# A change to a kernel

A Trainium2 kernel in Tile. Each change is traced through the code before it is run; then its result is given, and at the end why.

## The inputs

From the reference program:

~~~python
D_MODEL = 1024
BATCH = 1
SEQ = 512
DEPTH = 2
CHUNK = 64
Q_BLOCK = 128
PLE_DIM = 256
RMS_EPS = 1e-6
SB_HEADS = 8
SB_HEAD_DIM = 64
SB_WIDTH = SB_HEADS * SB_HEAD_DIM
DA_HEADS = 4
DA_HEAD_DIM = 64
DA_V_DIM = 2 * DA_HEAD_DIM
DA_QK_WIDTH = DA_HEADS * 2 * DA_HEAD_DIM
DA_WIDTH = DA_HEADS * DA_V_DIM
ROPE_THETA = 500000.0
ROPE_DIM = DA_HEAD_DIM // 4
N_GROUPS = 4
EXPERTS_PER_GROUP = 8
N_EXPERTS = N_GROUPS * EXPERTS_PER_GROUP
TOP_K = 2
EXPERT_HIDDEN = 256
MOE_BLOCK = 256
IN_SIZES = (SB_WIDTH, SB_WIDTH, SB_WIDTH, DA_QK_WIDTH, DA_QK_WIDTH, DA_WIDTH, D_MODEL, D_MODEL)
IN_WIDTH = sum(IN_SIZES)
IN_OFFSETS = tuple(int(o) for o in np.cumsum(IN_SIZES)[:-1])
DEPTH_2 = 1
HEAD_DIM = 64
SCALE = HEAD_DIM ** -0.5
NEG_INF = -1e30
EPS = 1e-6
A_GROUPS = ((128, 1), (512, 4), (2048, 16))
A_HEADS_PER_GROUP = 4
A_HEADS = A_HEADS_PER_GROUP * len(A_GROUPS)
A_WIDTH = A_HEADS * HEAD_DIM
A_OUT = A_HEADS_PER_GROUP * HEAD_DIM
LRU_WIDTH = D_MODEL // 2
LRU_C = 8.0
def setup_inputs(seed=0):
    out = dict(first_inputs(seed))
    for name, value in second_inputs(seed + 1).items():
        if name != "x":
            out[name + "_2"] = value
    return out
def setup_inputs(seed=0):
    import zlib
    import numpy as np
    out = dict(_drawn_inputs(seed))
    spreads = {}
    factors = {'b_router_group': 3.354,
     'g_ple': 14.838,
     'lru_ba_2': 42.466,
     'lru_bx_2': 8.0,
     'b_router_expert': 2.726}
    for name, (base, spread) in spreads.items():
        noise = np.random.default_rng([zlib.crc32(name.encode()), seed]).standard_normal(out[name].shape)
        drawn = base * np.exp(spread * noise) if base else spread * noise
        out[name] = jnp.asarray(drawn.astype(out[name].dtype))
    for name, factor in factors.items():
        out[name] = (out[name] * factor).astype(out[name].dtype)
    return out
~~~

## The kernel

This version passes the check below. Parts that the changes do not touch are left out, as marked.

~~~python
import math
from contextlib import ExitStack
import numpy as np
import concourse.bass as bass
import concourse.tile as tile
from concourse import mybir
from concourse.bass import ds
F32 = mybir.dt.float32
F32R = mybir.dt.float32r
BF16 = mybir.dt.bfloat16
I32 = mybir.dt.int32
AF = mybir.ActivationFunctionType
OP = mybir.AluOpType
AX = mybir.AxisListType
PSUM = bass.MemoryType.PSUM
S, D = 512, 1024
EPS = 1e-6
NEG = -1e30
MAGIC = 12582912.0
EARLY = dict(then=0, rope=-30, cut=20, norm=0, trans=0, route=0, fold=0, y=0, gather=0, hs=0, dma=0)
RAW, WHL, NWU = 4, 6, 5
HT = 4
LM, LH, LF = 1, 1, 3
GAT = (-25, -24, -23, -22, -9, -15, -13, -11, -9)
BAT = (-7, -5)
CAT = (40, 2)
ROPE_FREQ = (1.0, 0.1939227432012558, 0.03760603070259094, 0.007292664609849453, 0.0014142135623842478,
             0.00027424818836152554, 5.3182957344688475e-05, 1.0313385246263351e-05)
ROPE_SWAP = [(i + 8) % 16 if i < 16 else i for i in range(32)]
CONST = {}
def _const_array():
    cols = []
    pos = 0
    def put(name, a):
        nonlocal pos
        a = np.asarray(a, np.float32)
        cols.append(a)
        CONST[name] = (pos, a.shape[1])
        pos += a.shape[1]
# ... lines 40 to 46 left out
    put("iota", np.tile(np.arange(256), (128, 1)))
    put("slot", i[:, None] + 128 * np.arange(18)[None, :])
    put("down4", np.tile([4, 3, 2, 1], (128, 1)))
    put("down8", np.tile(np.arange(8, 0, -1), (128, 1)))
    put("d64", np.tile(1984 - 64 * np.arange(32), (128, 1)))
    put("e64", np.tile(64 * np.arange(32), (128, 1)))
# ... lines 53 to 63 left out
def _bucket(d):
    if d < 16:
        return max(d, 0)
    big = np.log(np.float32(d) / np.float32(16)) / np.float32(math.log(2048 / 16)) * np.float32(16)
    return min(16 + int(big), 31)
REL = {}
def _rel_array():
    cols = []
    pos = 0
    for name, n, top, ok, mul in (("c", 639, 511, lambda d: d >= 0, 1), ("a0", 383, 255, lambda d: 0 <= d <= 128, 1),
                                  ("a1", 255, 127, lambda d: d >= 0, 4),
                                  ("a2", 255, 127, lambda d: d >= 0 and d % 4 == 0, 4)):
        a = np.zeros((33, n), np.float32)
        for j in range(n):
            d = top - j
            a[_bucket(d * mul) if ok(d) else 32, j] = 1.0
        cols.append(a)
        REL[name] = (pos, n)
        pos += n
    return np.ascontiguousarray(np.concatenate(cols, 1))
CONST_ARRAY = _const_array()
REL_ARRAY = _rel_array()
class Kern:
    def __init__(self, ctx, tc, A, out, dbg=None, stop=None):
        self.tc, self.nc, self.A, self.out = tc, tc.nc, A, out
        self.dbg, self.stop = dbg or {}, stop
        self.n = 0
        self.const = ctx.enter_context(tc.tile_pool(name="const", bufs=1))
        self.sb = ctx.enter_context(tc.tile_pool(name="sb", bufs=1))
        self.ps = ctx.enter_context(tc.tile_pool(name="ps", bufs=1, space=PSUM))
        self.dr = ctx.enter_context(tc.tile_pool(name="dr", bufs=1, space=bass.MemoryType.DRAM))
        self.ph = None
        ctx.callback(lambda: self.ph.close())
        self.phase("mix")
    PHASES = {"mix": dict(tmp=7, g=4, f16=2, reset=1), "moe": dict(y=1, gs=2, g=4, X=2, hid=2, wu=NWU)}
    def phase(self, name):
        if self.ph is not None:
            self.ph.close()
        self.ph = ExitStack()
        self.n += 1
        self.phsb = self.ph.enter_context(self.tc.tile_pool(name=f"{name}{self.n}", bufs=1, reuse_waits="tile"))
        self.phbufs = dict(self.PHASES[name])
    def ring(self, tag, shape, dt):
        return self.t(tag, shape, dt, bufs={"raw": RAW, "wh": WHL}[tag])
    def t(self, tag, shape, dt=F32, bufs=None):
        self.n += 1
        if tag in self.phbufs:
            return self.phsb.tile(shape, dt, tag=tag, name=f"{tag}_{self.n}", bufs=self.phbufs[tag])
        return self.sb.tile(shape, dt, tag=tag, name=f"{tag}_{self.n}", bufs=bufs)
    BUFS = {"q": 12, "o": 8}
    def F4(self, shape, dt=F32, tag="tmp"):
        return self.t(tag, shape, dt, bufs=self.BUFS.get(tag))
    def small(self, shape, dt=F32):
        return self.t("small", shape, dt, bufs=16)
    def pst(self, tag, shape, bufs):
        self.n += 1
        return self.ps.tile(shape, F32, tag=tag, name=f"{tag}_{self.n}", bufs=bufs)
    def mmps(self, shape):
        return self.pst("mm", shape, 2)
    def cst(self, shape, dt=F32, name=None):
        self.n += 1
        return self.const.tile(shape, dt, name=f"c_{name or ''}{self.n}")
    def consts(self):
        nc = self.nc
        keep = CONST["keep"][1]
        c = self.cst([128, keep], name="all")
        nc.sync.dma_start(c, self.A["const"][:, 0:keep])
        self.c = {k: c[:, a:a + w] for k, (a, w) in CONST.items() if a < keep}
        self.ident = self.c["ident"]
# ... lines 133 to 145 left out
        self.before = self.cst([128, 128], BF16, name="before")
        nc.vector.tensor_copy(self.before, c["before"])
        self.onesb = self.cst([128, 128], BF16, name="onesb")
        nc.vector.tensor_scalar(self.onesb, c["nones"], -1.0, None, op0=OP.mult)
    def rope_tables(self):
# ... lines 151 to 157 left out
        self.trig = self.dr.tile([128, 2, S], F32, name="trig")
        cs = self.F4([128, 2, S])
# ... lines 160 to 178 left out
    def copyH(self, o, i, eng, scale=1.0):
        nc = self.nc
        if eng == "act":
            nc.scalar.activation(o, i, AF.Copy, scale=scale)
        elif isinstance(scale, float) and scale == 1.0:
            nc.vector.tensor_copy(o, i)
        else:
            nc.vector.tensor_scalar(o, i, scale, None, op0=OP.mult)
    def subL(self, o, i, h, eng, scale=1.0):
        nc = self.nc
        h = h.bitcast(F32)
        e = nc.gpsimd if eng == "pool" else nc.vector
        if not (isinstance(scale, float) and scale == 1.0):
            self.nc.vector.scalar_tensor_tensor(o, i, scale, h, op0=OP.mult, op1=OP.subtract)
        else:
            e.tensor_sub(o, i, h)
    def wload(self, src, a, b, eH="act", eL="dve"):
        raw = self.ring("raw", [128, a, b], F32)
        for d, ap in src:
            self.nc.sync.dma_start(raw if d is None else raw[:, :, d], ap)
        return self.wcut(raw, a, b, eH, eL)
    def early(self, what):
        return self.tc.high_priority(EARLY[what])
    def wcut(self, raw, a, b, eH="act", eL="dve"):
        h, l = (self.ring("wh", [128, a, b], F32R) for _ in range(2))
        with self.early("cut"):
            self.copyH(h, raw, eH)
            self.subL(l, raw, h, eL)
        return h, l
    def wk(self, w, c0, kh):
        return [(None, w[:, c0:c0 + 256].rearrange("(p k) c -> p k c", k=8)[:, kh * 4:kh * 4 + 4])]
    def wn(self, w, c0, kh):
        return [(None, w[kh * 512:kh * 512 + 512, c0:c0 + 256].rearrange("(k p) c -> p k c", p=128))]
    def mm3(self, ps, aH, aL, bH, bL, first, last):
        mm = self.nc.tensor.matmul
        mm(ps, aH, bH, start=first, stop=False, skip_group_check=True)
        mm(ps, aH, bL, start=False, stop=False, skip_group_check=True)
        mm(ps, aL, bH, start=False, stop=last, skip_group_check=True)
    def load_x(self, src, between=()):
        xs = []
        for tt in range(4):
            x = self.F4([128, D], tag="q")
            self.nc.sync.dma_start(x, src[tt * 128:(tt + 1) * 128, :])
            xs.append(x)
            if tt < len(between):
                between[tt]()
        return xs
    def bcast(self, src, n):
        return bass.AP(tensor=src.tensor, offset=src.offset, ap=[[0, 128], [1, n]])
    def gbcast(self, g):
        t = self.F4([128, D])
        self.nc.sync.dma_start(t, self.bcast(g, D))
        return t
# ... lines 232 to 238 left out
        for _ in range(3):
# ... lines 240 to 246 left out
    def squares(self, x, c, out):
        self.nc.scalar.activation(self.t("reset", [128, 256]), x[:, c * 256:c * 256 + 256], AF.Square,
                                  accum_out=out)
    def norm(self, x, gb, perm=True, tag="tmp", out=None, ss=None):
        nc = self.nc
        h = self.F4([128, 8, 128], tag=tag)
# ... lines 253 to 264 left out
    def scale_rows(self, h, x, r, gb):
        self.nc.vector.scalar_tensor_tensor(h.rearrange("t k p -> t p k"), x.rearrange("t (p k) -> t p k", k=8), r,
                                            gb.rearrange("t (p k) -> t p k", k=8), op0=OP.mult, op1=OP.mult)
    def stats(self, xs):
        ss = self.t("ss", [128, 4, 4], bufs=1)
        return ss, lambda c, tt: self.squares(xs[tt], c, ss[:, tt, c:c + 1])
# ... lines 271 to 274 left out
        ps = [self.F4([128, D], tag="q") for _ in range(4)]
        hs = []
        def then(c, tt):
            cs = slice(c * 256, c * 256 + 256)
            nc.gpsimd.tensor_mul(ps[tt][:, cs], xs[tt][:, cs], b1[:, cs])
            self.squares(xs[tt], c, ss[:, tt, 0, c:c + 1])
            self.squares(ps[tt], c, ss[:, tt, 1, c:c + 1])
            if c == 3:
                s = self.small([128, 2])
                nc.vector.reduce_sum(s, ss[:, tt], axis=AX.X)
                nc.vector.scalar_tensor_tensor(s[:, 1:2], s[:, 0:1], EPS, s[:, 1:2], op0=OP.mult, op1=OP.add)
                h = self.F4([128, 8, 128])
                self.scale_rows(h, ps[tt], self.rstd(s[:, 1:2], D, eps=EPS * EPS), b2)
                hs.append(h)
                nc.scalar.activation(xs[tt], ps[tt], AF.Copy, scale=self.rstd(s[:, 0:1], D))
                nc.sync.dma_start(dst[tt * 128:tt * 128 + 128, :], xs[tt])
        return then, hs
    def transpose_h(self, h, tt, hT):
        nc = self.nc
        ps = self.pst("z", [128, 8, 128], 2)
        sl = slice(tt * 128, (tt + 1) * 128)
        with self.early("trans"):
            for i in range(8):
                nc.tensor.transpose(ps[:, i, :], h[:, i, :], self.ident)
            for half, o in enumerate(hT):
                p = ps[:, half * 4:half * 4 + 4]
                nc.scalar.activation(o[:, 0, :, sl], p, AF.Copy)
                nc.vector.tensor_sub(o[:, 1, :, sl], p, o[:, 0, :, sl].bitcast(F32))
    def new_hT(self):
        return [self.t("f16", [128, 2, 4, S], F32R) for _ in range(2)]
# ... lines 305 to 310 left out
        for tt in range(4):
# ... lines 312 to 318 left out
    def hk(self, hT, k, hl, sl=slice(None)):
        return hT[k // 4][:, hl, k % 4, sl]
    def proj_f(self, hT, w, c0, eL="dve"):
        ps = [self.mmps([128, S]) for _ in range(2)]
        for kh in range(2):
            wc = self.wload(self.wk(w, c0, kh), 4, 256, eL=eL)
            for mt in range(2):
                sl = slice(mt * 128, (mt + 1) * 128)
                for k in range(4):
                    self.mm3(ps[mt], wc[0][:, k, sl], wc[1][:, k, sl], hT[kh][:, 0, k], hT[kh][:, 1, k],
                             kh == 0 and k == 0, kh == 1 and k == 3)
        return ps
    def split_ps(self, o, ps, scale=1.0, eL="dve"):
        self.copyH(o[:, 0], ps, "act", scale)
        self.subL(o[:, 1], ps, o[:, 0], eL, scale)
    def tanh_half(self, o, i):
        self.last_tanh = self.nc.scalar.activation(o, i, AF.Tanh, scale=0.5)
    def after(self, ins, first):
        self.tc.add_manual_dep(ins.ins, first.ins.name, mybir.DependencyInfo(
            mybir.DependencyClass.NoSync, mybir.DependencyReason.DATA), reason="activation tables")
    def log_table(self, behind):
        self.pre = self.nc.scalar.preload_act_table_set("natural_log_exp_and_others")
        self.after(self.pre, behind)
    def dump(self, name, ap):
        if name in self.dbg:
            self.nc.sync.dma_start(self.dbg[name], ap)
    def dump_f(self, name, tiles):
        if name in self.dbg:
            for i, o in enumerate(tiles):
                t = self.F4([128, S])
                self.nc.vector.tensor_add(t, o[:, 0].bitcast(F32), o[:, 1].bitcast(F32))
                self.nc.sync.dma_start(self.dbg[name][i * 128:(i + 1) * 128], t)
    def proj_qk(self, hT, w, cols, scale, rope=False):
        nc = self.nc
        r = []
        for ps in self.proj_f(hT, w, cols):
# ... lines 355 to 369 left out
        for tp in range(2):
# ... lines 371 to 395 left out
    def all_of(self, f, *a):
        r = []
        for _ in f(*a, r):
            pass
        return r
    def sb_mask(self, e, n):
        e = e[:, :, n - 128:n]
        self.nc.gpsimd.affine_select(out=e, in_=e, pattern=[[0, 2], [-1, 128]],
                                     compare_op=OP.is_gt, fill=0.0, base=0, channel_multiplier=1)
    def weigh(self, po, v, vc, w):
        nk = w[0].shape[1]
        for x, y in ((0, 0), (1, 0), (0, 1)):
            for kt in range(nk):
                self.nc.tensor.matmul(po, v[kt // 2][:, x, kt % 2, vc], w[y][:, kt, :], start=x + y + kt == 0,
                                      stop=y == 1 and kt == nk - 1, skip_group_check=True)
# ... lines 411 to 496 left out
        for tt in range(4):
# ... lines 498 to 501 left out
        for tt in range(4):
# ... lines 503 to 521 left out
    def add_out(self, xs, lhs, w, cfn, then=None):
        nc = self.nc
        for c in range(4):
            wc = [self.wload(cfn(w, c * 256, kh), 4, 256) for kh in range(2)]
            for tt in range(4):
# ... lines 527 to 533 left out
                if then is not None:
                    then(c, tt)
    def mix(self, l, x_src, xs, gb=None, ss=None):
        A, nc = self.A, self.nc
        w = A["w_in"][l]
# ... lines 539 to 548 left out
        self.reset = self.t("reset", [128, 2 * S])
# ... lines 550 to 561 left out
        gates = []
        def gate(c):
            g = [self.F4([128, 2, S], tag="g") for _ in range(2)]
            for i in range(2):
                for mt, ps in enumerate(self.proj_f(hT, w, 3072 + i * 1024 + c * 256)):
                    self.tanh_half(g[mt][:, i], ps)
            return g
# ... lines 569 to 636 left out
        def logits(c, sl, o):
            for j in range(2):
                self.mm3(lt[:, sl], wrs[:, 0, 2 * c + j], wrs[:, 1, 2 * c + j], o[:, 0, j], o[:, 1, j],
                         c == 0 and j == 0, c == 3 and j == 1)
        def then(c, tt):
            nonlocal todo
            now = [f for n, f in todo if n == 1]
            todo = [(n - 1, f) for n, f in todo if n > 1]
            for f in now:
                f()
            todo.append((1, lambda: turn(c, tt)))
            if c == 3 and tt == 3:
                todo.sort(key=lambda x: -x[0])
                todo.pop()[1]()
            if c == 3:
                h = self.norm(xs[tt], gb, out=r[:, tt:tt + 1])
                while tt == 3 and todo:
                    todo.sort(key=lambda x: -x[0])
                    todo.pop()[1]()
                o = [self.F4([128, 8, 128], F32R, "o") for _ in range(2)]
                self.copyH(o[0], h, "act")
                self.subL(o[1], h, o[0], "pool")
                hs.append(o)
        return then
    def moe_route(self, l, xs):
# ... lines 662 to 664 left out
        R = self.F4([128, 1024], tag="g")
        R2 = self.F4([128, 1024], tag="g")
        off = [0, 0]
        def cut(n, which=0):
            t = (R, R2)[which][:, off[which]:off[which] + n]
            off[which] += n
            assert off[which] <= 1024
            return t
# ... lines 673 to 677 left out
        ps = self.mmps([128, 4, 36])
        for tt in range(4):
# ... lines 680 to 688 left out
        c32 = lambda: cut(32).rearrange("p (t e) -> p t e", t=4)
        def first_max(x, mx, n, wt, tmp, oh):
            v.tensor_tensor(tmp, x, b4(mx, n), op=OP.is_equal)
            v.tensor_mul(tmp, tmp, wt[:, None, :].to_broadcast([128, 4, n]))
            m2 = c4()
            v.reduce_max(m2, tmp, axis=AX.X)
            v.tensor_tensor(oh, tmp, b4(m2, n), op=OP.is_equal)
# ... lines 696 to 708 left out
        E = cut(256, 1).rearrange("p (i t g e) -> p i t g e", i=2, t=4, g=4)
# ... lines 710 to 715 left out
        mm = nc.tensor.matmul
        mm(cp[:, 0], self.before, Eb, start=True, stop=False, skip_group_check=True)
        for tt in range(3):
            mm(cp[:, 0, tt + 1:], self.onesb, Eb[:, tt:tt + 1, :].to_broadcast([128, 3 - tt, 32]), start=False,
               stop=tt == 2, skip_group_check=True)
        for tt in range(4):
# ... lines 722 to 728 left out
        it = self.t("ovt", [1, 32], I32, bufs=1)
        v.tensor_scalar(it[:, 16:17], oe[0:1, 31:32], -1.0, 0.0, op0=OP.add, op1=OP.max)
        v.tensor_sub(dl, oe, nb)
        v.scalar_tensor_tensor(dl, dl, 64.0, self.c["d64"], op0=OP.mult, op1=OP.add)
        V, W = (cut(128, 1).rearrange("p (t e) -> p t e", t=4) for _ in range(2))
# ... lines 734 to 737 left out
        G = self.t("gates", [128, 4, 4], bufs=1)
# ... lines 739 to 757 left out
        GHL = self.t("ghl", [128, 4, 2, 3], F32R, bufs=1)
# ... lines 759 to 767 left out
    def moe(self, l, xs):
        A, nc = self.A, self.nc
        v = nc.vector
        mm = lambda *a, **k: nc.tensor.matmul(*a, **k, skip_group_check=True)
        wg, wu, wd = A["w_exp_gate"][l], A["w_exp_up"][l], A["w_exp_down"][l]
        pk = lambda w: w.rearrange("(p k) c -> p k c", k=8)
        NG = 17
        ne = lambda g: 1 if g == NG - 1 else 2
        IN, OUT = {}, {}
        for g, tags in ((0, ("raw", "raw", "wh", "wh")), (1, ("q",) * 4)):
            for c in range(4):
                for i in range(2):
                    t = self.t(tags[c], [128, 2, 2, 256], F32, bufs={"raw": RAW, "wh": WHL, "q": 12}[tags[c]])
                    for j, w in enumerate((wg, wu)):
                        nc.sync.dma_start(t[:, j], pk(w[2 * g + i])[:, 2 * c:2 * c + 2])
                    for k in range(2):
                        IN[g, i, 2 * c + k] = t[:, :, k]
        hs, G, GHL, oe, it = self.moe_route(l, xs)
        steps, up, dn = [], {}, {}
        for g in range(NG + 1):
            if g < NG:
                up[g] = len(steps)
                steps += [("up", g, j) for j in range(4 * ne(g))]
            if g > 0:
                if g == NG:
                    steps += [None] * 2
                dn[g - 1] = len(steps)
                steps += [("dn", g - 1, j) for j in range(2 * ne(g - 1))]
        N = len(steps)
        extra = []
        def weights(g, i):
            if g < NG - 1:
                return wg[2 * g + i], wu[2 * g + i], wd[2 * g + i]
            if not extra:
                e = nc.values_load(it[0:1, 0:1], engines=[mybir.EngineType.SP], min_val=0, max_val=31,
                                   skip_runtime_bounds_check_because="one of the 32 experts")
                extra.extend(w[ds(e, 1)].rearrange("o a b -> (o a) b") for w in (wg, wu, wd))
            return extra
        way_in = [(g, h, i) for g in range(2, NG) for h in range(2) for i in range(ne(g))]
        way_out = [(g, k, i) for g in range(NG) for k in range(2) for i in range(ne(g))]
        out_tags = ("wh",) * 2 + ("raw",) * 4 + ("wh",) * 4
        loads, nout = {}, [0]
        def load_in():
            if way_in:
                g, h, i = way_in.pop(0)
                t = self.t("wu", [128, 2, 4, 256])
                for j, w in enumerate(weights(g, i)[:2]):
                    nc.sync.dma_start(t[:, j], pk(w)[:, 4 * h:4 * h + 4])
                for k in range(4):
                    IN[g, i, 4 * h + k] = t[:, :, k]
                free = up[g] + (4 * h + 3 if ne(g) == 2 else 2 * h + 1)
                loads.setdefault(free, []).append(load_in)
        def load_out():
            if way_out:
                g, k, i = way_out.pop(0)
                tag = out_tags[nout[0] % 10]
                nout[0] += 1
                t = OUT[g, i, k] = self.t(tag, [128, 1024], F32, bufs={"raw": RAW, "wh": WHL}[tag])
                nc.sync.dma_start(t, weights(g, i)[2][k * 128:k * 128 + 128])
                loads.setdefault(dn[g] + (2 * k + 1 if ne(g) == 2 else 1), []).append(load_out)
        self.phase("moe")
        OHs, GSs, Xs, SG, Y, OHT, HID, PS = {}, {}, {}, {}, {}, {}, {}, {}
        todo = {}
        def at(s, *fs):
            todo.setdefault(max(s, 0), []).extend(fs)
        def gather_oh(u, tt):
            if tt == 0:
                pr = G[:, :, 2:4]
                if u > 0:
                    pr = self.small([128, 4, 2])
                    nc.vector.tensor_scalar(pr, G[:, :, 2:4], -256.0 * u, None, op0=OP.add)
                OHs[u] = self.F4([128, 4, 256], F32R, "g"), pr
            OH, pr = OHs[u]
            io = self.c["iota"]
            v.tensor_scalar(OH[:, tt], io, pr[:, tt, 0:1], None, op0=OP.is_equal)
            v.scalar_tensor_tensor(OH[:, tt], io, pr[:, tt, 1:2], OH[:, tt].bitcast(F32), op0=OP.is_equal, op1=OP.add)
        def gather_gates(u):
            OH = OHs[u][0]
            pg = self.pst("tp", [128, 2, 2, 3], 1)
            for p in range(2):
                for tt in range(4):
                    mm(pg[:, p], OH[:, tt, p * 128:p * 128 + 128], GHL[:, tt], start=p == 0 and tt == 0, stop=tt == 3)
            def gates():
                gs = self.small([128, 2, 4])
                v.tensor_copy(gs[:, :, 0:3], pg[:, :, 1])
                v.tensor_add(gs[:, :, 0:3], gs[:, :, 0:3], pg[:, :, 0])
                for p in range(2):
                    v.scalar_tensor_tensor(gs[:, p, 3:4], gs[:, p, 2:3], self.c["slot"][:, 2 * u + p:2 * u + p + 1],
                                           gs[:, p, 0:1], op0=OP.is_equal, op1=OP.mult)
                v.tensor_add(gs[:, :, 3], gs[:, :, 3], gs[:, :, 1])
                GSs[u] = gs[:, :, 3]
            return gates
        def gather_rows(u, kk):
            OH = OHs[u][0]
            if kk == 0:
                Xs[u] = self.t("X", [128, 8, 256])
            n = 128 * min(2, NG - 2 * u)
            pz = self.pst("z", [128, 2, 256], 2)
            for k in range(2):
                for hl in range(2):
                    for tt in range(4):
                        mm(pz[:, k, 0:n], hs[tt][hl][:, kk * 2 + k], OH[:, tt, 0:n],
                           start=k == 0 and hl == 0 and tt == 0, stop=hl == 1 and tt == 3)
            return lambda: self.copyH(Xs[u][:, kk * 2:kk * 2 + 2, 0:n], pz[:, :, 0:n], "act" if kk % 2 == 0 else "dve")
        def back(u, p):
            n = 64 * ne(2 * u + p)
            if p == 0:
                oh = self.F4([128, 2, 512], F32R, "g")
                OHT[2 * u], OHT[2 * u + 1] = oh[:, 0], oh[:, 1]
            tp = self.pst("tp", [128, 4, 128], 1)
            for tt in range(4):
                nc.tensor.transpose(tp[0:n, tt], OHs[u][0][:, tt, p * 128:p * 128 + n].bitcast(F32), self.ident)
            return lambda: nc.scalar.copy(OHT[2 * u + p][0:n], tp[0:n].rearrange("p t s -> p (t s)"))
        def gate(g, part):
            u, p = divmod(g, 2)
            r = slice(0, 64 * ne(g))
            if part == 0:
                SG[g] = self.t("gs", [128, 256])
                self.tanh_half(SG[g][r], PS["a", g][r, 0])
            else:
                sg, pa = SG[g], PS["a", g]
                v.scalar_tensor_tensor(sg[r], sg[r], 1.0, pa[r, 0], op0=OP.add, op1=OP.mult)
                v.scalar_tensor_tensor(sg[r], sg[r], GSs[u][r, p:p + 1], pa[r, 1], op0=OP.mult, op1=OP.mult)
        def hidden(g):
            n = 64 * ne(g)
            th = self.pst("tp", [128, 2, n], 1)
            for k in range(2):
                nc.tensor.transpose(th[:, k], SG[g][0:n, k * 128:k * 128 + 128], self.ident[0:n, 0:n])
            hid = HID[g] = self.t("hid", [128, 2, n])
            return lambda: nc.scalar.copy(hid, th)
        def rows(g, x):
            n = 64 * ne(g)
            py = PS["y", g][0:n]
            if x == 0:
                Y[g] = self.F4([128, 1024], F32R, "q"), self.F4([128, 1024], F32R, "q")
                self.copyH(Y[g][0][0:n], py, "act")
            else:
                self.subL(Y[g][1][0:n], py, Y[g][0][0:n], "dve")
        def combine(gs, tt, h):
            po = self.pst("o", [128, 512], 1)
            cs = slice(h * 512, h * 512 + 512)
            for g in gs:
                n = 64 * ne(g)
                for x in range(2):
                    mm(po, OHT[g][0:n, tt * 128:tt * 128 + 128], Y[g][x][0:n, cs], start=g == gs[0] and x == 0,
                       stop=g == gs[-1] and x == 1)
            return lambda: v.tensor_add(xs[tt][:, cs], xs[tt][:, cs], po)
        def fold(ps):
            o = self.t("y", [64, ps.shape[1]])
            nc.scalar.copy(o, ps[64:128])
            return o, lambda: v.tensor_add(o, o, ps[0:64])
        def folded(key, g, ps, then):
            o, add = fold(ps)
            def rest():
                add()
                PS[key, g] = o if key == "y" else o.rearrange("p (j c) -> p j c", j=2)
                then()
            return rest
        def work(s):
            kind, g, j = steps[s]
            two = ne(g) == 2
            if kind == "up":
                if j == 0:
                    PS["a", g] = self.mmps([128, 2, 256])
                pa, X = PS["a", g], Xs[g // 2]
                for i in range(2):
                    k, e = (j, i) if two else (2 * j + i, 0)
                    x0 = (g % 2 * 2 + e) * 64
                    mm(pa[64 * i:64 * i + 64], X[:, k, x0:x0 + 64], IN.pop((g, e, k)), start=j == 0, stop=j == 4 * ne(g) - 1)
                if j == 4 * ne(g) - 1:
                    if two:
                        at(s + 1, lambda: gate(g, 0))
                        at(s + 2, lambda: gate(g, 1))
                    else:
                        at(s + 1, lambda: folded("a", g, pa.rearrange("p j c -> p (j c)"),
                                                 lambda: (gate(g, 0), gate(g, 1))))
                    at(max(s + 4, dn[g] - HT), lambda: hidden(g))
            else:
                if j == 0:
                    PS["y", g] = self.pst("z", [128, 1024], 2)
                py = PS["y", g]
                for i in range(2):
                    k, q, e = (j // 2, j % 2, i) if two else (i, j, 0)
                    cs = slice(q * 512, q * 512 + 512)
                    mm(py[64 * i:64 * i + 64, cs], HID[g][:, k, 64 * e:64 * e + 64], OUT[g, e, k][:, cs],
                       start=k == 0 or not two, stop=k == 1 or not two)
                if j == 2 * ne(g) - 1:
                    if two:
                        at(s + 1, lambda: rows(g, 0))
                        at(s + 2, lambda: rows(g, 1))
                    else:
                        at(s + 1, lambda: folded("y", g, py, lambda: (rows(g, 0), rows(g, 1))))
            for f in loads.pop(s, ()):
                f()
        for u in range(1, 9):
            for tt in range(4):
                at(24 * u + GAT[tt], lambda u=u, tt=tt: gather_oh(u, tt))
            at(24 * u + GAT[4], lambda u=u: gather_gates(u))
            for kk in range(4):
                at(24 * u + GAT[5 + kk], lambda u=u, kk=kk: gather_rows(u, kk))
        for u in range(9):
            for p in range(2 if u < 8 else 1):
                at(max(24 * u + BAT[p], 2 + p), lambda u=u, p=p: back(u, p))
        for j in range(7):
            for x in range(8):
                at(min(CAT[0] + 24 * j + CAT[1] * x, N + x - 8), lambda j=j, x=x: combine((2 * j, 2 * j + 1), x // 2, x % 2))
        self.moe_overflow(l, xs, hs, G, it, oe)
        for n in range(10):
            if n < 2:
                load_out()
            if n < NWU:
                load_in()
        for tt in range(4):
            gather_oh(0, tt)
        for kk in range(4):
            gather_rows(0, kk)()
        gather_gates(0)()
        self.moe_blocks(oe, it)
        ET = mybir.EngineType
        with self.tc.manual_schedule(engines={ET.PE, ET.Activation, ET.DVE, ET.Pool}):
            for s in range(N + 8):
                for f in todo.pop(s, ()):
                    f = f()
                    if callable(f):
                        at(s + 1, f)
                if s in (3, 7) and s < N:
                    for _ in range(4):
                        loads.setdefault(s, []).append(load_out)
                if s < N and steps[s]:
                    work(s)
            assert not todo and not way_in and not way_out
        for t0 in (0, 2):
            po = [self.pst("z", [128, 2, 512], 2) for _ in range(2)]
            for g in range(14, NG):
                for tt in (t0, t0 + 1):
                    for h in range(2):
                        for x in range(2):
                            mm(po[tt - t0][:, h], OHT[g][0:64 * ne(g), tt * 128:tt * 128 + 128],
                               Y[g][x][0:64 * ne(g), h * 512:h * 512 + 512], start=g == 14 and x == 0, stop=g == NG - 1 and x == 1)
            for tt in (t0, t0 + 1):
                v.tensor_add(xs[tt], xs[tt], po[tt - t0].rearrange("p h c -> p (h c)"))
        self.phase("mix")
    def moe_blocks(self, oe, it):
        v = self.nc.vector
        ft = self.t("y", [1, 16, 32])
        v.tensor_tensor(ft, oe[0:1, None, :].to_broadcast([1, 16, 32]),
                        self.c["iota"][0:1, 0:16, None].to_broadcast([1, 16, 32]), op=OP.is_le)
        fe = self.small([1, 16])
        v.reduce_sum(fe, ft, axis=AX.X)
        v.tensor_scalar(it[:, 0:16], fe, 31.0, None, op0=OP.min)
    def moe_overflow(self, l, xs, hs, G, it, oe):
        A, nc = self.A, self.nc
        v = nc.vector
        mm = lambda *a, **k: nc.tensor.matmul(*a, **k, skip_group_check=True)
        ws = [A[n][l] for n in ("w_exp_gate", "w_exp_up", "w_exp_down")]
        base = self.t("ovb", [128, 1], bufs=1)
        v.memset(base, 2112.0)
        n = nc.values_load(it[0:1, 16:17], min_val=0, max_val=15,
                           skip_runtime_bounds_check_because="1024 rows make at most 16 blocks past the first")
        with self.tc.For_i(0, n) as i:
            self.moe_blocks(oe, it)
            e = nc.values_load(it[0:1, ds(i + 1, 1)], engines=[mybir.EngineType.SP], min_val=0, max_val=31,
                               skip_runtime_bounds_check_because="a block belongs to one of the 32 experts")
            wg, wu, wd = [w[ds(e, 1)].rearrange("o a b -> (o a) b") for w in ws]
            pr = self.small([128, 4, 2])
            v.tensor_scalar(pr, G[:, :, 2:4], base, None, op0=OP.subtract)
            OH = self.F4([128, 4, 64], F32R, "g")
# ... lines 1035 to 1039 left out
            for tt in range(4):
                mm(pg, OH[:, tt].bitcast(F32), G[:, tt, 0:4], start=tt == 0, stop=tt == 3)
            gs = self.small([64, 4])
            v.tensor_scalar(gs[:, 0:1], pg[:, 2:3], base[0:64], None, op0=OP.subtract)
            v.tensor_tensor(gs[:, 0:1], gs[:, 0:1], self.c["slot"][0:64, 0:1], op=OP.is_equal)
            v.tensor_mul(gs[:, 1:2], pg[:, 0:1], gs[:, 0:1])
            v.tensor_scalar(gs[:, 0:1], gs[:, 0:1], 0.0, None, op0=OP.is_equal)
            v.tensor_mul(gs[:, 2:3], pg[:, 1:2], gs[:, 0:1])
            v.tensor_add(gs[:, 1:2], gs[:, 1:2], gs[:, 2:3])
            v.tensor_scalar(gs[:, 1:2], gs[:, 1:2], 0.5, None, op0=OP.mult)
            X = self.t("X", [128, 8, 64])
            pz = self.pst("z", [128, 8, 64], 2)
            for k in range(8):
                for hl in range(2):
                    for tt in range(4):
                        mm(pz[:, k], hs[tt][hl][:, k], OH[:, tt], start=k + hl + tt == 0, stop=hl == 1 and tt == 3)
            nc.scalar.copy(X, pz)
            pa = self.mmps([128, 2, 256])
# ... lines 1058 to 1107 left out
        for tt in range(4):
# ... lines 1109 to 1116 left out
        for tt in range(4):
# ... lines 1118 to 1146 left out
    def rel_tables(self):
# ... lines 1148 to 1156 left out
        for name, h0, nh in (("c", 12, 8), ("a0", 0, 4), ("a1", 4, 4), ("a2", 8, 4)):
# ... lines 1158 to 1167 left out
            d = self.dr.tile([nh, n + 1], F32, name=f"rel_{name}")
            nc.sync.dma_start(d[:, 0:n], b[:, 0:n])
            self.rel[name] = (d, n + 1)
    def rel_tile(self, name, h0, n, tag):
        d, pitch = self.rel[name]
        ap = d[:]
        w = self.ring("raw", [128, 2, n], F32) if tag == "raw" else self.F4([128, 2, n], tag=tag)
        self.nc.sync.dma_start(w, bass.AP(tensor=ap.tensor, offset=ap.offset + h0 * pitch,
                                          ap=[[1, 128], [pitch, 2], [1, n]]))
        return w
# ... lines 1178 to 1337 left out
    def lru(self, hT, w, between, after):
# ... lines 1339 to 1344 left out
        tp = self.pst("tp", [128, 32], 1)
        nc.tensor.transpose(tp, pr, self.ident[0:32, 0:32])
        P = self.t("lrup", [128, 8, 4], bufs=1)
# ... lines 1348 to 1444 left out
    def hybrid(self, x_src, hs=None):
# ... lines 1446 to 1465 left out
        gates = {}
        def gate(c, i):
            g = gates[c, i] = self.F4([128, 2, S], tag="g")
            for mt, ps in enumerate(self.proj_f(hT, w, 4864 + i * 1024 + c * 256, "pool")):
                self.tanh_half(g[:, mt], ps)
        oA = []
        def between(i):
            if i == 0:
                self.dilated_weights(lse)
            else:
                oA.extend(self.dilated_sum(lse, ogs))
# ... lines 1477 to 1505 left out
    def ffn(self, xs, ss, then):
# ... lines 1507 to 1511 left out
        hid = []
# ... lines 1513 to 1522 left out
        rows = lambda c, k0, kc: [(None, wd[k0 * 128:(k0 + kc) * 128, c * 256:c * 256 + 256].rearrange("(k p) c -> p k c", p=128))]
        def add(c, tt, acc):
            cs = slice(c * 256, c * 256 + 256)
            nc.vector.tensor_add(xs[tt][:, cs], xs[tt][:, cs], acc)
            then(c, tt)
# ... lines 1528 to 1548 left out
        for tt in range(4):
            sl = slice(tt * 128, tt * 128 + 128)
            acc = self.mmps([128, 256])
            for k in range(22):
                w = ws[k // 4]
                self.mm3(acc, hid[k][:, 0, sl], hid[k][:, 1, sl], w[0][:, k % 4], w[1][:, k % 4], k == 0, k == 21)
            add(3, tt, acc)
    def last_norm(self, xs, g, dst):
# ... lines 1557 to 1559 left out
        ps = [self.F4([128, D], tag=tag) for tag in ("o", "o", "g", "g")]
        def then(c, tt):
            cs = slice(c * 256, c * 256 + 256)
            self.squares(xs[tt], c, ss[:, tt, c:c + 1])
            (nc.gpsimd if c < 3 else nc.vector).tensor_mul(ps[tt][:, cs], xs[tt][:, cs], gb[:, cs])
            if c == 3:
                s = self.small([128, 1])
                nc.vector.reduce_sum(s, ss[:, tt], axis=AX.X)
                r = self.rstd(s, D)
                nc.scalar.activation(ps[tt][:, 0:512], ps[tt][:, 0:512], AF.Copy, scale=r)
                nc.vector.tensor_scalar(ps[tt][:, 512:1024], ps[tt][:, 512:1024], r, None, op0=OP.mult)
                nc.sync.dma_start(dst[tt * 128:tt * 128 + 128, :], ps[tt])
        return then
def build(tc, A, out, dbg=None, stop=None):
    with ExitStack() as ctx:
        K = Kern(ctx, tc, A, out, dbg, stop)
        def dump(name, xs):
            for tt in range(4):
                K.dump(f"{name}_{tt}", xs[tt])
        def spill(name, xs):
            d = K.dr.tile([S, D], F32, name=name)
            for tt in range(4):
                K.nc.sync.dma_start(d[tt * 128:tt * 128 + 128, :], xs[tt])
            return d
        gb = []
        first = K.load_x(A["x"][0], (lambda: gb.append(K.gbcast(A["g_mix"][0])), K.consts))
        src, xs, ss = A["x"][0], first, None
        for l in range(2):
            xs = K.mix(l, src, xs, gb.pop() if gb else None, ss)
            dump("x1", xs)
            K.moe(l, xs)
            dump("x2", xs)
            if l == 0:
                then = None
            else:
                src = K.dr.tile([S, D], F32, name="x_2")
# ... lines 1596 to 1600 left out
                K.log_table(K.last_tanh)
        xs, ss = K.hybrid(src, hs)
        dump("y1", xs)
        K.ffn(xs, ss, K.last_norm(xs, A["g_final_2"], out))
_INS = ['x', 'p', 'positions', 'g_mix', 'w_in', 'lam_q1', 'lam_k1', 'lam_q2', 'lam_k2', 'g_subln', 'w_br_a',
        'w_br_b', 'w_o', 'g_ffn', 'w_router_group', 'b_router_group', 'w_router_expert', 'b_router_expert',
        'w_exp_gate', 'w_exp_up', 'w_exp_down', 'g_ple', 'w_ple', 'w_ple_gate', 'g_final', 'rel_bias_2',
        'g_mix_2', 'w_in_2', 'conv_w_2', 'conv_b_2', 'lru_wa_2', 'lru_ba_2', 'lru_wx_2', 'lru_bx_2',
        'lru_lam_2', 'p_a_2', 'p_b_2', 'p_c_2', 'w_out_2', 'g_ffn_2', 'w_gu_2', 'w_down_2', 'g_final_2']
def kernel(**inputs):
    import concourse.bacc as _bacc
    from concourse.bass_utils import run_bass_kernel_spmd as _run
    nc = _bacc.Bacc("TRN2", target_bir_lowering=False, num_devices=1)
    arrays = {f"in_{n}_dram": np.ascontiguousarray(inputs[n]) for n in _INS}
    arrays["const_dram"] = CONST_ARRAY
    arrays["rel_dram"] = REL_ARRAY
    aps = {n: nc.dram_tensor(n, a.shape, mybir.dt.from_np(a.dtype), kind="ExternalInput").ap()
           for n, a in arrays.items()}
    A = {n: aps[f"in_{n}_dram"] for n in _INS}
    A["const"], A["rel"] = aps["const_dram"], aps["rel_dram"]
    out = nc.dram_tensor("out_0_dram", (1, S, D), F32, kind="ExternalOutput").ap()
    with tile.TileContext(nc) as tc:
        build(tc, A, out[0])
    r = _run(nc, [arrays], core_ids=[0])
    return r.results[0]["out_0_dram"]
~~~

## The check

Each version is built for the chip and then run in the instruction-level simulator with its race detector on. The run must end, and the outputs must be finite and agree with the reference within bounds. A version can fail by a data race, a semaphore race, a deadlock, NaN or inf, wrong values, a read of memory that it has not written, or a refusal by the build. The simulator fills memory that was never written with NaN and refuses most reads of bytes that still belong to an earlier tile. Tile gives a tile its slot at its first write; tiles of one tag take their slots in the order in which the code first writes them, while other ready work may be reordered; a deadlock over slots is found when the kernel is built. The race detector takes semaphore waits and drains, with what follows from them, as order. Queue order serves between TensorE's matmuls and transposes, except in the row-tile case below; on another engine it does not order a compute instruction's write after an earlier compute instruction's read, whatever the distance. It also counts as data races, when nothing orders them, two engines on one PSUM bank and 32-partition quadrant, reads included; two matmuls from different row tiles of one tiling mode into one bank and quadrant; and two Pool instructions in which different Q7 cores both read or both write the same 16 partitions, the cores being counted from each operand's start partition. A wait on an engine's compute instruction covers its earlier compute instructions. Most reads of SBUF or PSUM bytes last written under another tensor's name are refused, padding included.

## Change 1, to the kernel above

~~~diff
--- before.py
+++ after.py
@@ -18,12 +18,8 @@
 NEG = -1e30
 MAGIC = 12582912.0
 EARLY = dict(then=0, rope=-30, cut=20, norm=0, trans=0, route=0, fold=0, y=0, gather=0, hs=0, dma=0)
-RAW, WHL, NWU = 4, 6, 5
-HT = 4
+RAW, WHL, NWU = 4, 6, 6
 LM, LH, LF = 1, 1, 3
-GAT = (-25, -24, -23, -22, -9, -15, -13, -11, -9)
-BAT = (-7, -5)
-CAT = (40, 2)
 ROPE_FREQ = (1.0, 0.1939227432012558, 0.03760603070259094, 0.007292664609849453, 0.0014142135623842478,
              0.00027424818836152554, 5.3182957344688475e-05, 1.0313385246263351e-05)
 ROPE_SWAP = [(i + 8) % 16 if i < 16 else i for i in range(32)]
@@ -95,7 +91,7 @@
         self.ph = None
         ctx.callback(lambda: self.ph.close())
         self.phase("mix")
-    PHASES = {"mix": dict(tmp=7, g=4, f16=2, reset=1), "moe": dict(y=1, gs=2, g=4, X=2, hid=2, wu=NWU)}
+    PHASES = {"mix": dict(tmp=7, g=4, f16=2, reset=1), "moe": dict(y=1, gs=2, g=5, X=2, hid=2, wu=NWU)}
     def phase(self, name):
         if self.ph is not None:
             self.ph.close()
@@ -787,12 +783,12 @@
         for g in range(NG + 1):
             if g < NG:
                 up[g] = len(steps)
-                steps += [("up", g, j) for j in range(4 * ne(g))]
+                steps.append(("up", g))
             if g > 0:
                 if g == NG:
-                    steps += [None] * 2
+                    steps.append(None)
                 dn[g - 1] = len(steps)
-                steps += [("dn", g - 1, j) for j in range(2 * ne(g - 1))]
+                steps.append(("dn", g - 1))
         N = len(steps)
         extra = []
         def weights(g, i):
@@ -815,8 +811,7 @@
                     nc.sync.dma_start(t[:, j], pk(w)[:, 4 * h:4 * h + 4])
                 for k in range(4):
                     IN[g, i, 4 * h + k] = t[:, :, k]
-                free = up[g] + (4 * h + 3 if ne(g) == 2 else 2 * h + 1)
-                loads.setdefault(free, []).append(load_in)
+                loads.setdefault((up[g], 4 * h + 3), []).append(load_in)
         def load_out():
             if way_out:
                 g, k, i = way_out.pop(0)
@@ -824,7 +819,7 @@
                 nout[0] += 1
                 t = OUT[g, i, k] = self.t(tag, [128, 1024], F32, bufs={"raw": RAW, "wh": WHL}[tag])
                 nc.sync.dma_start(t, weights(g, i)[2][k * 128:k * 128 + 128])
-                loads.setdefault(dn[g] + (2 * k + 1 if ne(g) == 2 else 1), []).append(load_out)
+                loads.setdefault((dn[g], 2 * k + 1), []).append(load_out)
         self.phase("moe")
         OHs, GSs, Xs, SG, Y, OHT, HID, PS = {}, {}, {}, {}, {}, {}, {}, {}
         todo = {}
@@ -924,53 +919,54 @@
                 then()
             return rest
         def work(s):
-            kind, g, j = steps[s]
+            kind, g = steps[s]
             two = ne(g) == 2
             if kind == "up":
-                if j == 0:
-                    PS["a", g] = self.mmps([128, 2, 256])
-                pa, X = PS["a", g], Xs[g // 2]
-                for i in range(2):
-                    k, e = (j, i) if two else (2 * j + i, 0)
-                    x0 = (g % 2 * 2 + e) * 64
-                    mm(pa[64 * i:64 * i + 64], X[:, k, x0:x0 + 64], IN.pop((g, e, k)), start=j == 0, stop=j == 4 * ne(g) - 1)
-                if j == 4 * ne(g) - 1:
-                    if two:
-                        at(s + 1, lambda: gate(g, 0))
-                        at(s + 2, lambda: gate(g, 1))
-                    else:
-                        at(s + 1, lambda: folded("a", g, pa.rearrange("p j c -> p (j c)"),
-                                                 lambda: (gate(g, 0), gate(g, 1))))
-                    at(max(s + 4, dn[g] - HT), lambda: hidden(g))
+                pa, X = self.mmps([128, 2, 256]), Xs[g // 2]
+                PS["a", g] = pa
+                n = 4 * ne(g)
+                for j in range(n):
+                    for i in range(2):
+                        k, e = (j, i) if two else (2 * j + i, 0)
+                        x0 = (g % 2 * 2 + e) * 64
+                        mm(pa[64 * i:64 * i + 64], X[:, k, x0:x0 + 64], IN.pop((g, e, k)), start=j == 0, stop=j == n - 1)
+                    for f in loads.pop((s, k), ()):
+                        f()
+                if two:
+                    gate(g, 0)
+                    gate(g, 1)
+                else:
+                    at(s + 1, lambda: folded("a", g, pa.rearrange("p j c -> p (j c)"), lambda: (gate(g, 0), gate(g, 1))))
+                at(max(s + 2, dn[g] - 1) + (not two), lambda: hidden(g))
             else:
-                if j == 0:
-                    PS["y", g] = self.pst("z", [128, 1024], 2)
-                py = PS["y", g]
-                for i in range(2):
-                    k, q, e = (j // 2, j % 2, i) if two else (i, j, 0)
-                    cs = slice(q * 512, q * 512 + 512)
-                    mm(py[64 * i:64 * i + 64, cs], HID[g][:, k, 64 * e:64 * e + 64], OUT[g, e, k][:, cs],
-                       start=k == 0 or not two, stop=k == 1 or not two)
-                if j == 2 * ne(g) - 1:
-                    if two:
-                        at(s + 1, lambda: rows(g, 0))
-                        at(s + 2, lambda: rows(g, 1))
-                    else:
-                        at(s + 1, lambda: folded("y", g, py, lambda: (rows(g, 0), rows(g, 1))))
-            for f in loads.pop(s, ()):
-                f()
+                py = PS["y", g] = self.pst("z", [128, 1024], 2)
+                n = 2 * ne(g)
+                for j in range(n):
+                    for i in range(2):
+                        k, q, e = (j // 2, j % 2, i) if two else (i, j, 0)
+                        cs = slice(q * 512, q * 512 + 512)
+                        mm(py[64 * i:64 * i + 64, cs], HID[g][:, k, 64 * e:64 * e + 64], OUT[g, e, k][:, cs],
+                           start=k == 0 or not two, stop=k == 1 or not two)
+                    for f in loads.pop((s, j), ()):
+                        f()
+                if two:
+                    rows(g, 0)
+                    rows(g, 1)
+                else:
+                    at(s + 1, lambda: folded("y", g, py, lambda: (rows(g, 0), rows(g, 1))))
         for u in range(1, 9):
             for tt in range(4):
-                at(24 * u + GAT[tt], lambda u=u, tt=tt: gather_oh(u, tt))
-            at(24 * u + GAT[4], lambda u=u: gather_gates(u))
-            for kk in range(4):
-                at(24 * u + GAT[5 + kk], lambda u=u, kk=kk: gather_rows(u, kk))
-        for u in range(9):
-            for p in range(2 if u < 8 else 1):
-                at(max(24 * u + BAT[p], 2 + p), lambda u=u, p=p: back(u, p))
-        for j in range(7):
-            for x in range(8):
-                at(min(CAT[0] + 24 * j + CAT[1] * x, N + x - 8), lambda j=j, x=x: combine((2 * j, 2 * j + 1), x // 2, x % 2))
+                at(4 * u - 6 + tt // 2, lambda u=u, tt=tt: gather_oh(u, tt))
+            at(max(4 * u - 3, 1), lambda u=u: gather_gates(u))
+        for x in range(4):
+            for u in range(9):
+                if u:
+                    at(max(4 * u - 4 + x, 1), lambda u=u, x=x: gather_rows(u, x))
+                if x < 2 and 2 * u + x < NG:
+                    at(max(4 * u - 2 + x, 1 + x), lambda u=u, x=x: back(u, x))
+            for j in range(7):
+                for y in range(2):
+                    at(min(4 * j + 6 + x, N), lambda j=j, x=x, y=y: combine((2 * j, 2 * j + 1), x, y))
         self.moe_overflow(l, xs, hs, G, it, oe)
         for n in range(10):
             if n < 2:
@@ -983,6 +979,8 @@
             gather_rows(0, kk)()
         gather_gates(0)()
         self.moe_blocks(oe, it)
+        for k in (3, 7):
+            loads.setdefault((0, k), []).extend([load_out] * 4)
         ET = mybir.EngineType
         with self.tc.manual_schedule(engines={ET.PE, ET.Activation, ET.DVE, ET.Pool}):
             for s in range(N + 8):
@@ -990,9 +988,6 @@
                     f = f()
                     if callable(f):
                         at(s + 1, f)
-                if s in (3, 7) and s < N:
-                    for _ in range(4):
-                        loads.setdefault(s, []).append(load_out)
                 if s < N and steps[s]:
                     work(s)
             assert not todo and not way_in and not way_out
@@ -1610,7 +1605,7 @@
 def kernel(**inputs):
     import concourse.bacc as _bacc
     from concourse.bass_utils import run_bass_kernel_spmd as _run
-    nc = _bacc.Bacc("TRN2", target_bir_lowering=False, num_devices=1)
+    nc = _bacc.Bacc("TRN2", target_bir_lowering=False, num_devices=1, dynamic_dma_scratch_size=1024)
     arrays = {f"in_{n}_dram": np.ascontiguousarray(inputs[n]) for n in _INS}
     arrays["const_dram"] = CONST_ARRAY
     arrays["rel_dram"] = REL_ARRAY
~~~

### Trace

1. Hunks in order.
 - Constants: `NWU` goes from 5 to 6; `HT`, `GAT`, `BAT` and `CAT` go.
 - `PHASES["moe"]`: tag `g` goes from 4 to 5 and `wu` to 6.
 - `steps`: one entry per group and kind instead of one per j; the two `None` become one.
 - `load_in` and `load_out`: keys of `loads` become pairs (step, k or j).
 - `work`: loops over j inside; `gate` and `rows` run inline for two-expert groups; `hidden` is placed at `max(s + 2, dn[g] - 1) + (not two)`.
 - Placement of `gather_oh`, `gather_gates`, `gather_rows`, `back` and `combine`: new step numbers (PSUM tags `tp`, `z`, `o`; SBUF tags `g`, `X`).
 - The eight extra `load_out` move to keys (0,3) and (0,7).
 - `Bacc` gets `dynamic_dma_scratch_size=1024`.

2. Removed names. `HT`, `GAT`, `BAT` and `CAT` are used in the printed old code only inside `moe`, and every such line is rewritten. No printed NameError remains.

3. Space. Per partition, the old moe phase holds y 4 KiB, gs 2, g 16, X 16, hid 2, wu 40, which is 80 KiB. The mix phase holds tmp 28, g 16, f16 32, reset 4, also 80. The new moe phase holds y 4, gs 2, g 20, X 16, hid 2, wu 48, which is 92 KiB, so 12 KiB more. The Trainium skill puts the descriptor scratch of the software path at 16 KiB per partition (SBUF page), so a scratch of 1024 bytes would give back about 15 KiB if the argument is in that unit. All printed DMAs are issued from `nc.sync`, which does not use that ring. The constant pool is partly left out, so the whole total cannot be formed. Nothing here shows a refusal.

4. Step numbers, run by hand. g=0: `up[0]=0`. g=1: `up[1]=1`, `dn[0]=2`. g=2: `up[2]=3`, `dn[1]=4`. In general `up[g]=2g-1` for g≥1 and `dn[g]=2g+2`. g=16: `up[16]=31`, `dn[15]=32`. g=17: `None` at 33, `dn[16]=34`, so N=35. The loop runs s from 0 to 42.

5. Loads. For "up" with two experts k=j, so keys (up[g],3) and (up[g],7) are popped. For g=16, k ends at 1, 3, 5, 7, so both keys are met too. For "dn", keys (dn[g],1) and (dn[g],3) are popped at j=1 and j=3; for g=16, j stops at 1, leaving key (34,3), but `way_out` is empty by then. `way_out` has 16·4+2 = 66 entries; ten are started by step 0 and each freed tile starts another. dn0 needs OUT[0, 0..1, 0..1], four tiles, which the first ten cover. This closes by the counts.

6. What the loop does with returned callables. Its unchanged lines are `f = f()`, then `if callable(f): at(s + 1, f)`, and only after that `work(s)`. So a placed function's second half runs at s+1, before `work(s+1)` but after `work(s)`. Any consumer at step s of a function placed at s precedes the second half.

7. Does `hidden` finish before its "dn"? `hidden(g)` transposes into `th`, takes `hid = HID[g] = self.t("hid", ...)`, and ends with `return lambda: nc.scalar.copy(hid, th)`. That copy is the only write of `hid`.
 - Middle trip, g=5: s=9, s+2=11, dn=12, dn-1=11. `hidden` at 11, copy at 12, `work(12)` after it. Right.
 - First trip, g=0: s=0, s+2=2, dn[0]-1=1, so `hidden(0)` is at 2. The copy goes to step 3. `work(2)` is `("dn", 0)`, whose matmuls read `HID[g][:, k, 64 * e:64 * e + 64]`. All eight matmuls are issued before the copy.
 - Last trip, g=16: s=31, max(33, 33)+1 = 34, copy at 35, while `work(34)` is dn16. The same fault.
 The old code placed it at `max(s + 4, dn[g] - HT)`: for g=0, up ends at step 7 and dn[0] is 16, so 12, with the copy at 13, before 16. The finding is therefore new with this change.

8. Could a dependency repair the order? Dependencies are taken from accesses in code order: at the matmul no write of this tile exists, so the later copy becomes a write after a read. Also, `manual_schedule` names PE, Activation, DVE and Pool, so each of these engines keeps the loop's instructions in code order. The `hid` tile has not even been given its slot, since a slot comes with the first write. No other line writes these bytes under that name.

9. Does `X` have the same trouble? `gather_rows(u, x)` is placed at `max(4 * u - 4 + x, 1)` and returns the `copyH` into `Xs[u]`. For u=1: x=0 and x=1 at step 1 (copies at 2), x=2 at step 2 (copy at 3), x=3 at step 3 (copy at 4). `up[2]=3` reads `X[:, k, x0:x0 + 64]` for k=0..7 in `work(3)`. Slices 6 and 7 are written at step 4, so `work(3)` reads them unwritten. For u=4: x=3 at 15, copy at 16, `up[8]=15`. The fault recurs for every u from 1 to 8. The prelude calls `gather_rows(0, kk)()`, so u=0 is complete.

10. Remaining placements, briefly. `gather_gates(1)` at 1, its `gates` at 2, before `gate(2, 1)` in `work(3)`: in time. `gather_oh(1, tt)` at 0, before `gather_rows(1, 0)` at 1: in time. `back(0, p)` at 1 and 2, copies at 2 and 3; `combine` for j=0 begins at 6: in time. `combine` for j=6 starts at 30, after `rows(13)` at 28. `folded("y", 16)` comes at 35, its rest at 36, inside the loop's 43 trips, so the `todo` assertion holds.

11. Weighing. Two reads come before their writes in code order on every schedule: `HID[0]` at step 2, wholly unwritten, and then a quarter of `X` at step 3. The first met is `HID[0]`. It should appear as a read of memory that this tile never wrote, either found as such when the tile is traced or in the simulator. Less likely, the missing slot shows itself as a build refusal or a slot deadlock; NaN would only follow if the read were let through. The forecast is failure by a read of unwritten memory.

Verdict before the run: it reads memory that it has not written, or goes out of bounds (chance of passing: 4 in 100).

### Result

The version deadlocked.

~~~text
DeadlockException: Deadlock detected!
Tile o_1149_6951 (needed by I-6952, InstDMACopy from kernel.py::1101) is waiting for a slot of tag 'o' of pool 'sb' (bufs=8); all of that tag's slots are held by o_612_3924, o_613_3925, o_620_3971, o_621_3972, o_627_4019, o_628_4020, o_634_4087, o_635_4088.
Tile tp_740_4649 (needed by I-4650, InstMatmult from kernel.py::874) is waiting for a slot of tag 'tp' of pool 'ps' (bufs=1); all of that tag's slots are held by tp_738_4639.
Tile wh_756_4763 (needed by I-4764, InstDMACopy from kernel.py::821) is waiting for a slot of tag 'wh' of pool 'sb' (bufs=6); all of that tag's slots are held by wh_708_4465, wh_710_4470, wh_733_4627, wh_734_4629, wh_735_4631, wh_736_4633.
Tile raw_758_4771 (needed by I-4772, InstDMACopy from kernel.py::821) is waiting for a slot of tag 'raw' of pool 'sb' (bufs=4); all of that tag's slots are held by raw_729_4611, raw_730_4613, raw_731_4615, raw_732_4617.
Tile wu_767_4822 (needed by I-4823, InstDMACopy from kernel.py::811) is waiting for a slot of tag 'wu' of pool 'moe675' (bufs=6); all of that tag's slots are held by wu_709_4467, wu_711_4472, wu_712_4475, wu_713_4478, wu_714_4481, wu_715_4484.
If the tiles on a line above must be live at the same time, raise bufs= for their tag or give some of them another tag.
  line 1617, in kernel: with tile.TileContext(nc) as tc:
~~~

## Trying a fix

The message has transposes of `back` (line 874) waiting with tile tp_740 for the only `tp` slot, held by tp_738. The new placements put `gather_gates(1)` and `back(0, 0)` both at step 1, in that order. The first fills tp_738, but its reader `gates` is deferred to step 2. On DVE that reader follows the now inline `gate(1, 1)`, whose matmuls in `work(1)` follow the waiting transposes on PE: a cycle. The raw, wh, wu and o lines wait behind it. A repair must put each reader before the next tile of its tag. Moving `back` alone would leave two `combine` halves on the single `o` slot, and the late writes of trace steps 7 and 9. Calling the second half at once, as the prelude does, mends all of them.

~~~diff
--- before.py
+++ after.py
@@ -988,5 +988,5 @@
                     f = f()
                     if callable(f):
-                        at(s + 1, f)
+                        f()
                 if s < N and steps[s]:
                     work(s)
~~~

Every `tp`, `o` and `z` tile is now read before the next is filled, `HID[0]` is written before `work(2)`, and the last quarter of `X` before `work(3)`. Counted by steps, `g` peaks at exactly five live tiles and `q` at twelve; `gs`, `hid` and `X` need two each. The remaining risk is the 12 KiB of extra space, which rests on `dynamic_dma_scratch_size=1024` and left-out pools. The counts close, so a pass is likely. Chance of passing: 85 in 100.

The patched version passed the check.

The run confirms that running each second half at once breaks the cycle, and that the space fits; no chip ran the patched version. It cures the fault by putting every second half before `work(s)` in code order, more than `tp` alone needed. The sentence "A repair must put each reader before the next tile of its tag" is too strict: a later reader is safe where neither it nor anything ahead of it on its engine needs PE work at or behind the waiting claim, as in the earlier kernel below. The count of twelve for `q` takes the four `xs` tiles to be of that tag, and the lines of `mix` that would show it are left out. Two other forecast words are off: `hid` never holds two ("`hid` and `X` need two each"), since `hidden(g + 1)` follows dn g; and "every" `z` tile fails after the loop, where `po` fills both slots before a read.

## Why change 1 failed

A slot is freed only after its tile's last use, here a read, and `manual_schedule` keeps each named engine in code order; for these tiles both rest on the code and the message. The earlier kernel deferred too: `back(0, 1)` at step 3 even claimed `tp` ahead of the copy of `back(0, 0)`. That copy, however, stood behind nothing that needed later PE work, as `gate(0, 0)` came only at step 8.

On a chip. The build stops while the instructions are being ordered, so no program exists and nothing reaches a chip.

The trace in hindsight. Step 10 went wrong: "`gather_gates(1)` at 1, its `gates` at 2" and "`back(0, p)` at 1 and 2", both judged "in time". Each was tested only against its consumer; the shared slot was never counted. Both functions call `self.pst("tp", ..., 1)`, and step 6 had already noted that the second half comes after `work(s)`. Listing claims and releases for steps 1 and 2 would have shown it. The step's `combine` line missed the same thing: each of its steps claims the single slot of PSUM tag `o` twice, for y=0 and y=1, before the first release.

Step 11 went wrong as well: it forecast a read of unwritten memory, and mentioned a slot deadlock only as a lesser outcome, for `HID[0]`, a tile the message does not name.

Steps 7 and 9 do stand as traced: `HID[0]` and slices 6 and 7 of `X` are read before their writes in code order. What the check would have said of them was not run. The patched version has neither fault, since `f()` places those copies before `work(2)` and `work(3)`.

To carry over. When work under a manual schedule is packed into coarser steps while evacuations stay deferred by one step, list for each tag, in PSUM or SBUF, every claim and release in each engine's order. On an engine that the manual schedule names, a claim made while all slots of its tag are held deadlocks if every release that could serve it stands behind work that needs what the claiming engine does at or after that claim. With a single slot, a second claim before the first release is already a claim made while all slots are held.
